# A change to a kernel

A Trainium2 kernel in raw Bass. Each change is traced through the code before it is run; then its result is given, and at the end why.

## The inputs

From the reference program:

~~~python
D_MODEL = 1024
BATCH = 1
SEQ = 256
DEPTH = 2
HEAD_DIM = 64
N_MIX_HEADS = D_MODEL // HEAD_DIM
CONV_WIDTH = D_MODEL // 4
CONV_GROUPS = CONV_WIDTH // HEAD_DIM
RET_HEADS = (N_MIX_HEADS - CONV_GROUPS) // 2
MOBA_HEADS = N_MIX_HEADS - CONV_GROUPS - RET_HEADS
RET_WIDTH = RET_HEADS * HEAD_DIM
MOBA_WIDTH = MOBA_HEADS * HEAD_DIM
IN_COLS = 4 * RET_WIDTH + 3 * MOBA_WIDTH + 3 * CONV_WIDTH
CONV_K = 3
RET_CHUNK = 128
MOBA_BLOCK = 256
MOBA_TOPK = 3
MOBA_Q_CHUNK = 16
REL_BUCKETS = 32
REL_MAX_DIST = 128
ROPE_BASE = 10000.0
D_FF = 256 * ((8 * D_MODEL // 3 + 255) // 256)
DN_ALPHA = (2.0 * DEPTH) ** 0.25
DN_BETA = (8.0 * DEPTH) ** -0.25
LN_EPS = 1e-5
F32 = jnp.float32
CTX_LEN = 256
GRID_W = 64
N_Q_HEADS = 8
N_KV_HEADS = 2
GQA_GROUP = N_Q_HEADS // N_KV_HEADS
Q_WIDTH = N_Q_HEADS * HEAD_DIM
KV_WIDTH = N_KV_HEADS * HEAD_DIM
CONV_WIDTH_2 = D_MODEL - Q_WIDTH
CONV_KERNEL = 31
IN_COLS_2 = Q_WIDTH + 2 * KV_WIDTH + 2 * CONV_WIDTH_2
Q_BLOCK = 128
def setup_inputs(seed=0):
    out = dict(first_inputs(seed))
    for name, value in second_inputs(seed + 1).items():
        if name != "x":
            out[name + "_2"] = value
    return out
def setup_inputs(seed=0):
    import zlib
    import numpy as np
    out = dict(_drawn_inputs(seed))
    spreads = {}
    factors = {'rel_bias': 3.522,
     'q_gain_2': 8.0,
     'k_gain_2': 8.0,
     'conv_b_2': 3.861,
     'ln_g_2': 4.602,
     'ln_b_2': 5.14,
     'beta_attn_2': 5.265,
     'beta_conv_2': 5.383,
     'final_g_2': 2.825}
    for name, (base, spread) in spreads.items():
        noise = np.random.default_rng([zlib.crc32(name.encode()), seed]).standard_normal(out[name].shape)
        drawn = base * np.exp(spread * noise) if base else spread * noise
        out[name] = __import__('jax').numpy.asarray(drawn.astype(out[name].dtype))
    for name, factor in factors.items():
        out[name] = (out[name] * factor).astype(out[name].dtype)
    return out
~~~

## The kernel

This version passes the check below. Parts that the changes do not touch are left out, as marked.

~~~python
from collections import namedtuple
from contextlib import ExitStack
import concourse.bass as bass
import numpy as np
from concourse import mybir
F32 = mybir.dt.float32
I32 = mybir.dt.int32
U32 = mybir.dt.uint32
ALU = mybir.AluOpType
ACT = mybir.ActivationFunctionType
AX = mybir.AxisListType.X
P = 128
D = 1024
S = 256
TT = S // P
DK = D // P
L = 2
# ... lines 18 to 35 left out
PICKS = EH * TOPK
# ... lines 37 to 39 left out
RING = 8
BESIDE = RING + TT
(SLOT_ROWS, SLOT_G, SLOT_PROJ, SLOT_KV, SLOT_W0B, SLOT_W1B, SLOT_W0A, SLOT_W1A,
 SLOT_W2A, SLOT_W2B, SLOT_W3A, SLOT_W3B) = range(12)
SLOT_FROM_TO = [(0, 72), (0, 76), (0, 76), (0, 76), (0, 256), (0, 256), (24, 256), (24, 256), (76, 256), (76, 256), (76, 256), (76, 256)]
SLOTS_OF_CHUNK = [(SLOT_W0A, SLOT_W0B), (SLOT_W1A,), (SLOT_W2A, SLOT_W2B), (SLOT_W3A, SLOT_W3B)]
PLACES = 8
Fetch = namedtuple("Fetch", ["slot", "place", "turn", "follows", "first"])
def ring_plan(n_rows):
    last, of_row, turns, in_place = [-1] * len(SLOT_FROM_TO), [], [0] * PLACES, [-1] * PLACES
    for n in range(n_rows):
        slot = min((i for i, (a, b) in enumerate(SLOT_FROM_TO) if a <= n < b), key=lambda i: (last[i], i))
        place = slot % PLACES
        of_row.append(Fetch(slot, place, turns[place], in_place[place], last[slot] < 0))
        last[slot] = in_place[place] = n
        turns[place] += 1
# ... lines 56 to 62 stand in the diff
WCOL = 4096
MODS_N, MODP, MODW = 6, 4, D // 4
MOD_SETUP, MOD_BESIDE = 2, 6
# ... lines 66 to 68 left out
PAIRED = sum((a1 - a0) * nb for a0, a1, nb in PAIRED_ROWS)
# ... lines 70 to 73 left out
PER_LAYER = ("inputs_loaded rows_loaded late_rows_loaded stored groups_done dve_step silu_ready gates_loaded stat_ready "
             "root_ready norm_ready xT_ready cols_ready proj_ready conv_in_ready rot_ready qkT_ready max_ready probs_ready "
             "probsT_ready ret_ready conv_ready conv_read pad_ready diag_ready act_in_ready act_out_ready merged_ready "
# ... lines 77 to 87 left out
    def of(self, *name):
        return self.at[name]
class Banks:
    def __init__(self, pe, banks):
        self.pe, self.banks, self.i, self.read_out = pe, banks, 0, {}
    def take(self, sem, value):
        b = self.banks[self.i % len(self.banks)]
        self.i += 1
        self.hold(b, sem, value)
# ... lines 97 to 104 left out
    def hold(self, b, sem, value):
        if b in self.read_out:
            self.pe.wait_ge(*self.read_out[b])
        self.read_out[b] = (sem, value)
class Count:
    def __init__(self):
        self.n, self.reg, self.per = 0, 0, 0
    def next(self, step=1):
        self.n += step
        return self.value()
    def value(self):
        return self.n if self.per == 0 else self.n + self.reg * self.per
    def enter(self, reg, per):
        self.reg, self.per, self.start = reg, per, self.n
    def leave(self, rounds):
        assert self.n - self.start == self.per, (self.n - self.start, self.per)
        self.n = self.start + self.per * rounds
        self.per = 0
def program(nc, A, out):
    with ExitStack() as ctx:
# ... lines 125 to 132 left out
        row_landed = [sem(f"row_landed{i}") for i in range(BESIDE)]
# ... lines 134 to 147 left out
        left_used = sem("left_used")
# ... lines 149 to 165 left out
        cs_dram = nc.dram_tensor("cs_dram", (L, P, D), F32, kind="Internal").ap()
# ... lines 167 to 174 left out
        X = sbuf("X", [P, TT, D])
# ... lines 176 to 178 left out
        ROWS = sbuf("ROWS", [P, RING, D])
        H = sbuf("H", [P, TT, D])
        ACC = sbuf("ACC", [P, TT, D])
        PROD = sbuf("PROD", [P, D])
# ... lines 183 to 192 left out
        COEF = sbuf("COEF", [P, TT, PICKS])
# ... lines 194 to 209 left out
        def dve_chain(dve, s):
            count = Count()
            def link(ins):
                ins.then_inc(s.dve_step, 1)
                dve.wait_ge(s.dve_step, count.next())
            link.count = count
            return link
        def transposes(pe, s, banks, groups, name, src, n_k, sem_, base, width=P):
# ... lines 218 to 230 left out
        def weights_in(pe, s, chunk, first=0):
            if first and chunk < WS:
                pe.wait_ge(first_loaded[chunk], 16 * first)
            else:
                pe.wait_ge(s.weights_loaded[chunk % WS], 16 * (chunk // WS + (0 if first else 1)))
# ... lines 236 to 244 left out
        def mod_rows(engine, l, who):
            engine.dma_start(MODR, mod_dram[l][who:who + 1, 0:2 * D].rearrange("o (k p) -> (o k) p", p=P)).then_inc(small_loaded, 16)
        def small_load(sp, l, who):
            mod_rows(sp, l, who)
# ... lines 249 to 260 left out
        def pair_slot(n):
            slot = ROW_AT[n].slot
            if slot < SLOT_W0B:
                return B["EARLY"][slot]
            i, half = {SLOT_W0B: (0, 1), SLOT_W1B: (1, 1), SLOT_W0A: (0, 0), SLOT_W1A: (1, 0),
                       SLOT_W2A: (2, 0), SLOT_W2B: (2, 1), SLOT_W3A: (3, 0), SLOT_W3B: (3, 1)}[slot]
# ... lines 267 to 271 left out
        def pair_in(engine, l, n):
            place = ROW_AT[n].place
            engine.wait_ge(pair_landed[place], 16 * (l * TURNS_TAKEN[place] + ROW_AT[n].turn + 1))
        def beside_slot(l, n):
            i = (l * 2 * PICKS + n) % BESIDE
            return ROWS[:, i, :] if i < RING else ACC[:, i - RING, :]
        def beside_in(engine, l, n):
# ... lines 279 to 289 stand in the diff
                ROWS[:, left_slot(i), :], None, one_by_one, bass.IndirectOffsetOnAxis(IDXV[L - 1][:, m:m + 1], 0),
            ).then_inc(row_landed[left_slot(i)], 16)
        def mod_half(g):
# ... lines 293 to 321 left out
        def mod_pe(pe, s, banks, groups, g):
            pe.wait_ge(mod_landed(g), 16 * sum(MODP if MOD_HOME[i] in PIECES else 1 for i in range(g + 1) if mod_landed(i) is mod_landed(g)))
# ... lines 324 to 336 left out
        def mod_act(act, s, groups, g):
# ... lines 338 to 343 left out
            for who in range(2):
                act.dma_start(mod_dram[l, who, i * D:(i + 1) * D].rearrange("(j n) -> j n", j=MODP), mod_rows_of(g)[who:P:32, :]
                              ).then_inc(mod_stored[g % 2], 16)
        def mod_stored_to(engine, g):
            engine.wait_ge(mod_stored[0], 32 * (g // 2 + 1))
            if g:
                engine.wait_ge(mod_stored[1], 32 * ((g + 1) // 2))
# ... lines 351 to 424 left out
        def stream_pe_in(pe, s, banks, groups, B, beside=None, first=0, turned=0):
# ... lines 426 to 447 left out
            pe.wait_ge(s.rot_ready, 1)
            transposes(pe, s, banks, groups, "qk", lambda t, k: B["QR"][:, t, k * P:(k + 1) * P], 6, s.qkT_ready, 0)
            pe.wait_ge(s.qkT_ready, 3)
        def context_mixer_pe(pe, s, banks, groups, B, beside):
# ... lines 452 to 455 left out
            for i in range(n + 3):
# ... lines 457 to 473 left out
                if i == CONV_STEP:
                    pe.wait_ge(s.conv_ready, 2)
                    banks.put_back(5)
                    for t in range(TT):
# ... lines 478 to 480 left out
                        ins.then_inc(s.groups_done, groups.mark("convT", t))
# ... lines 482 to 536 left out
        def peer_pe(pe, s, banks, groups, B, heads, first=0):
# ... lines 538 to 577 left out
        def latent_mixer_pe(pe, s, banks, groups, B, first):
# ... lines 579 to 615 left out
            def turn_conv(t):
# ... lines 617 to 619 left out
                ins.then_inc(s.groups_done, groups.mark("convT", t))
# ... lines 621 to 627 left out
            def product(name, t, c, sem, value):
# ... lines 629 to 632 left out
                b = banks.take(sem, value)
# ... lines 634 to 637 left out
            banks.hold(5, s.conv_ready, 2)
# ... lines 639 to 646 left out
            pe.wait_ge(s.conv_ready, 2)
# ... lines 648 to 656 left out
            turn_branch("Y", 0)
# ... lines 658 to 660 left out
            for c in range(2):
                product("Y", 0, c, s.mix_read, c + 1)
# ... lines 663 to 665 left out
            turn_branch("Y", 1)
            for c in range(2):
                product("Y", 1, c, s.y_read, 2 + c + 1)
# ... lines 669 to 679 left out
            for b in (2, 3):
                groups.at["left", b] = banks.read_out[b]
# ... lines 682 to 705 left out
            return {4: lambda: queries(0, 2), 6: lambda: key_scores(0, 2), 8: second_turn, 12: lambda: second_product(0),
                    18: lambda: second_product(1), 24: lambda: queries(0, 3), 27: lambda: key_scores(0, 3), 33: lambda: turn_h(1),
                    37: lambda: queries(1, 0), 44: lambda: queries(0, 4), 48: lambda: key_scores(0, 4), 54: lambda: queries(1, 1),
                    62: lambda: queries(1, 2), 70: lambda: queries(1, 3), 80: lambda: key_scores(1, 0), 83: lambda: key_scores(1, 1),
# ... lines 710 to 716 stand in the diff
            for c in range(0 if first else WS):
                name, o, n = CHUNKS2[c]
                sp.dma_start(wslot(c, DK, n), wview(name, l, o, n)).then_inc(s.weights_loaded[c], 16)
            def gates():
                for i in range(3):
                    sp.dma_start(B["ROW"][i], m[:, (2 + i) * D:(3 + i) * D].to_broadcast([P, D])).then_inc(s.gates_loaded, 16)
            def late_chunk(c):
                name, o, n = CHUNKS2[c]
                sp.dma_start(wslot(c % WS, DK, n), wview(name, l, o, n)).then_inc(s.weights_loaded[c % WS], 16)
            if beside:
                beside(late_chunk, gates)
# ... lines 728 to 736 stand in the diff
                    late_chunk(c)
            sp.wait_ge(s.rot_ready, 1)
            for c in range(2):
                sp.dma_start(B["KEYS"].rearrange("p (h c d) -> p h c d", h=EH, c=2)[:, :, c, :],
                             A["peer_keys_2"][l][:, c].rearrange("h k d -> k h d")).then_inc(s.late_rows_loaded, 16)
# ... lines 742 to 761 left out
        def stream_act_in(act, s, groups, B, nk, beside=None, left=False, turned=0, rooted=0):
# ... lines 763 to 769 left out
            for j in range(8):
# ... lines 771 to 773 left out
                if left and j == 0:
                    act.wait_ge(left_used, 2)
                nc.scalar.activation(B["U"][:, j, :], PS[:, b, 0:S], ACT.Identity if j < 4 else ACT.Sigmoid
                                     ).then_inc(s.conv_in_ready, 1)
            if beside:
                beside(0)
# ... lines 780 to 787 left out
        def context_mixer_act(act, s, groups, B, beside):
# ... lines 789 to 797 left out
            for i in range(n + 2):
                if i - 1 in MOD_STEPS:
                    beside(1 + MOD_STEPS.index(i - 1))
                if i == CONV_STEP - 1:
                    act.wait_ge(s.groups_done, groups.of("conv"))
                    nc.scalar.activation(B["U"][:, 3, :], PS[:, 5, 0:S], ACT.Identity, bias=B["COLC"][:, 3, TAPS2:TAPS2 + 1]).then_inc(s.conv_ready, 1)
                if i == CONV_STEP + 1:
                    root(act, s, TT, 3, 1.0, 0)
                if i == n:
                    act.wait_ge(s.act_in_ready, 1)
                    nc.scalar.activation(B["Y"], B["Y"], ACT.Silu).then_inc(s.act_out_ready, 1)
# ... lines 809 to 824 left out
            for t in range(TT):
                for c in range(2):
                    b = bank("y", c, t)
                    nc.scalar.activation(H[:, t, c * 512:(c + 1) * 512], PS[:, b, :], ACT.Copy, scale=ri[:, 0, t:t + 1]).then_inc(s.y_read, 1)
# ... lines 829 to 836 left out
            for t in range(TT):
# ... lines 838 to 843 left out
                if t == 0:
                    beside(MOD_BETWEEN)
# ... lines 846 to 868 left out
        def latent_mixer_act(act, s, groups, B, left):
# ... lines 870 to 884 left out
            def silu(t):
                act.wait_ge(s.act_in_ready, t + 1)
                nc.scalar.activation(B["Y"][:, t, :], B["Y"][:, t, :], ACT.Silu).then_inc(s.act_out_ready, 1)
            def branch_turned(name, t):
                b = bank("catT", name, t)
                k0, beta = {"O": (0, TAPS2 + 1), "Y": (4, TAPS2 + 2)}[name]
# ... lines 891 to 899 left out
            nc.scalar.activation(B["U"][:, 3, :], PS[:, 5, 0:S], ACT.Identity, bias=B["COLC"][:, 3, TAPS2:TAPS2 + 1]).then_inc(s.conv_ready, 1)
# ... lines 901 to 910 left out
            branch_turned("O", 0)
            branch_turned("Y", 0)
            silu(1)
# ... lines 914 to 920 stand in the diff
            exps(12)
            probs_turned(10)
            branch_turned("Y", 1)
            root(act, s, 1, 5, 1.0 / D, 1)
            for c in range(2):
                b = bank("product", "Y", 1, c)
                nc.scalar.copy(H[:, 1, c * 512:(c + 1) * 512], PS[:, b, :]).then_inc(s.y_read, 1)
            for g in range(2):
                b = bank("keys", g)
                nc.scalar.copy(B["KPT"][:, 4 * g:4 * g + 4, :].rearrange("p h k -> p (h k)"), PS[:, b, :]
                               ).then_inc(s.keysT_ready, 1)
            exps(13)
# ... lines 933 to 938 stand in the diff
            copy_h(s, 0)
            exps(14)
            probs_turned(12)
# ... lines 942 to 951 left out
            def second_scores(u):
                if u == 0:
                    act.wait_ge(s.scaled_rows_used, LAST_USE[SLOT_ROWS] + 1)
# ... lines 955 to 961 left out
        def copy_h(s, t):
            nc.scalar.copy(h_of(t), H[:, t, :]).then_inc(s.h_copied, 1)
        def softmax_act(act, s, B, t, h0, h1, searched):
            act.wait_ge(s.act_in_ready, searched)
            e = B["EI"][:, 2 + t, h0 * TOPK:h1 * TOPK]
            nc.scalar.activation(e, e, ACT.Exp).then_inc(s.act_out_ready, 1)
        def diag(k):
            side = (CT if k < 16 else XT)[:].rearrange("p k s -> p (k s)")
# ... lines 970 to 976 stand in the diff
                        last = L * 2 * PICKS - LEFT - 1
                        pool.wait_ge(beside_used, last - (last - left_slot(i)) % BESIDE + 1)
                    left_fetch(i)
            pool.wait_ge(s.cols_ready, 1)
            for k in range(TAPS2):
# ... lines 982 to 987 stand in the diff
                ins.then_inc(s.stat_ready, 1)
                cur["stat"] += 1
# ... lines 990 to 1005 left out
        def stream_dve_stat(dve, norms, SRC, t):
            statistic, _, _, sum_squares = norms
            statistic(sum_squares(lambda _: SRC[:, t, :], D, 1))
        def stream_dve_norm(dve, s, norms, B, SRC, t):
            r = norms[1](t, 1)
            nc.vector.tensor_scalar(CT_tok(B)[:, t, :], SRC[:, t, :], r[:, 0:1], None, ALU.mult).then_inc(s.norm_ready, 1)
# ... lines 1012 to 1017 left out
        def stream_dve_head(dve, s, norms, groups, B, SRC, t):
            stream_dve_stat(dve, norms, SRC, t)
# ... lines 1020 to 1040 stand in the diff
            link(nc.vector.memset(B["PAD"][:, :, HALO + S:S + 2 * HALO], 0.0))
            dve.wait_ge(s.proj_ready, 4)
            q = B["PROJ"][:, :, 0:640].rearrange("p t (h d) -> p t h d", h=10)
# ... lines 1044 to 1082 left out
            dve.sem_inc(s.rot_ready, 1)
# ... lines 1084 to 1087 left out
        def taps_for(s, link, B):
            def tap_step(k):
# ... lines 1090 to 1097 left out
                else:
                    ins.then_inc(s.conv_ready, 1)
            return tap_step
        def context_mixer_dve(dve, s, link, norms, groups, B, SRC):
            statistic, inverse, inverse_root, sum_squares = norms
            tap_step = taps_for(s, link, B)
            n, nk = TT * QH, S
            def conv_norm(step):
                if step == 0:
                    for t in range(TT):
                        dve.wait_ge(s.groups_done, groups.of("convT", t))
                        link(nc.vector.bn_stats(B["BN"][:, t, 0:6], PS[:, groups.at["convT", t, "bank"], :]))
                        link(nc.vector.bn_aggr(B["BN"][:, t, 6:8], B["BN"][:, t, 0:6]))
                    statistic(nc.vector.tensor_copy(st[:, 1, 0:TT], B["BN"][:, :, 7]))
                elif step == 1:
                    r = inverse(3, TT)
                    for t in range(TT):
                        nc.vector.tensor_scalar(B["Y"][:, t, :], PS[:, groups.at["convT", t, "bank"], :], B["BN"][:, t, 6:7], r[:, t:t + 1],
                                                ALU.subtract, ALU.mult).then_inc(s.conv_read, 1)
                else:
                    dve.wait_ge(s.conv_read, TT)
                    link(nc.vector.tensor_tensor(B["Y"], B["Y"], LNR[:, 0:1, :].to_broadcast([P, TT, CW2]), ALU.mult))
                    nc.vector.tensor_tensor(B["Y"], B["Y"], LNR[:, 1:2, :].to_broadcast([P, TT, CW2]), ALU.add).then_inc(s.act_in_ready, 1)
# ... lines 1121 to 1129 left out
            statistic(sum_squares(lambda t: B["Y"][:, t, :], CW2))
# ... lines 1131 to 1146 left out
            for t in range(TT):
                dve.wait_ge(s.y_read, 2 * t + 2)
                for c in range(2):
                    dve.wait_ge(s.groups_done, groups.of("mix", c, t))
                    cols = slice(c * 512, (c + 1) * 512)
                    nc.vector.scalar_tensor_tensor(H[:, t, cols], PS[:, groups.at["mix", c, t, "bank"], :], o_scale[:, t:t + 1],
                                                   H[:, t, cols], ALU.mult, ALU.add).then_inc(s.mix_read, 1)
                dve.wait_ge(s.mix_read, 2 * t + 2)
                link(nc.vector.tensor_tensor(H[:, t, :], H[:, t, :], B["ROW"][0], ALU.mult))
                nc.vector.tensor_tensor(SRC[:, t, :], SRC[:, t, :], H[:, t, :], ALU.add).then_inc(s.merged_ready, 1)
                dve.wait_ge(s.merged_ready, 2 + t)
# ... lines 1158 to 1164 stand in the diff
                dve.wait_ge(s.groups_done, groups.of("score", i))
                nc.vector.tensor_reduce(B["NMAX"][:, i:i + 1], PS[:, groups.at["score", i, "bank"], 0:2 * S], AX, ALU.max,
                                        negate=True).then_inc(s.max_ready, 1)
            def conv_stat(t):
                dve.wait_ge(s.groups_done, groups.of("convT", t))
                link(nc.vector.bn_stats(B["BN"][:, t, 0:6], PS[:, groups.at["convT", t, "bank"], :]))
                link(nc.vector.bn_aggr(B["BN"][:, t, 6:8], B["BN"][:, t, 0:6]))
            def conv_norm(t, r):
                nc.vector.tensor_scalar(B["Y"][:, t, :], PS[:, groups.at["convT", t, "bank"], :], B["BN"][:, t, 6:7], r[:, t:t + 1],
                                        ALU.subtract, ALU.mult).then_inc(s.conv_read, 1)
                dve.wait_ge(s.conv_read, t + 1)
                link(nc.vector.tensor_tensor(B["Y"][:, t, :], B["Y"][:, t, :], LNR[:, 0, :], ALU.mult))
                nc.vector.tensor_tensor(B["Y"][:, t, :], B["Y"][:, t, :], LNR[:, 1, :], ALU.add).then_inc(s.act_in_ready, 1)
# ... lines 1178 to 1188 left out
            def add_product(name, t, c, scale):
                dve.wait_ge(s.groups_done, groups.of("product", name, t, c))
                dve.wait_ge(s.y_read, 2 * t + c + 1)
                cols = slice(c * 512, (c + 1) * 512)
                nc.vector.scalar_tensor_tensor(H[:, t, cols], PS[:, groups.at["product", name, t, c, "bank"], :], scale,
                                               H[:, t, cols], ALU.mult, ALU.add).then_inc(s.mix_read, 1)
            def onto_x(t):
                nc.vector.tensor_tensor(SRC[:, t, :], SRC[:, t, :], H[:, t, :], ALU.add).then_inc(s.merged_ready, 1)
                dve.wait_ge(s.merged_ready, 2 * t + 2)
            def scaled_h(t, i):
                r = inverse(i, 1)
                link(nc.vector.scalar_tensor_tensor(H[:, t, :], SRC[:, t, :], r[:, 0:1], B["ROW"][2], ALU.mult, ALU.mult))
            def shifted_h(t):
                nc.vector.tensor_tensor(H[:, t, :], H[:, t, :], B["ROW"][1], ALU.add).then_inc(s.h_ready, 1)
# ... lines 1203 to 1216 left out
            conv_norm(1, r)
            maximum(11)
            dve.wait_ge(s.act_out_ready, 1)
# ... lines 1220 to 1236 stand in the diff
                merge_heads(1)
                link(squares(B["O"][:, 1, :], 6, 0))
            def second_stat():
                dve.wait_ge(s.act_out_ready, 2)
                statistic(squares(B["Y"][:, 1, :], 6, 1))
# ... lines 1242 to 1244 left out
            def second_gate():
                dve.wait_ge(s.mix_read, 4)
                link(nc.vector.scalar_tensor_tensor(H[:, 1, :], H[:, 1, :], ri[:, 0, 1:2], B["ROW"][0], ALU.mult, ALU.mult))
            def second_x():
                onto_x(1)
                statistic(squares(SRC[:, 1, :], 7, 0))
            return {"key": lambda: maximum(15)}, {
                2: second_heads, 3: second_stat, 7: second_ratio, 16: lambda: add_product("O", 1, 0, ri[:, 0, 2:3]),
                22: lambda: add_product("O", 1, 1, ri[:, 0, 2:3]), 23: second_gate, 24: second_x,
                29: lambda: scaled_h(1, 7), 30: lambda: shifted_h(1)}
        def search_for(dve, s, link, B, heads, latent, silus):
# ... lines 1256 to 1309 left out
            def search_pairs(t, h0, h1):
# ... lines 1311 to 1314 left out
                first = tv[:, :, 0, :].rearrange("p h (k o) -> p h k o", o=1)
# ... lines 1316 to 1358 left out
                nc.vector.tensor_tensor(ei, B["BV"][:, these], B["BV"][:, these, 0:1].to_broadcast([P, n, TOPK]), ALU.subtract
                                        ).then_inc(s.act_in_ready, 1)
# ... lines 1361 to 1370 left out
        with ExitStack() as ph:
# ... lines 1372 to 1416 left out
            def bias_act(act):
# ... lines 1418 to 1422 left out
                act.dma_start(bias_dram[:, 0:5 * NB], AR[:, 6 * D:6 * D + 5 * NB]).then_inc(s.stored, 16)
                act.dma_start(bias_dram[:, 5 * NB:6 * NB], HANK[5]).then_inc(s.stored, 16)
# ... lines 1425 to 1440 left out
            def setup_act(act):
# ... lines 1442 to 1449 left out
                act.dma_start(rel_dram.ap(), RELT).then_inc(s.stored, 16)
# ... lines 1451 to 1489 left out
            def context_pe(pe):
# ... lines 1491 to 1496 left out
                def beside(banks, i):
# ... lines 1498 to 1504 left out
            def context_sp(sp):
                s, groups = layers[1], of_context
                setup_sp(sp)
                def beside(late_chunk, gates):
# ... lines 1509 to 1530 left out
                sp.dma_start(cx_dram, CXF).then_inc(s.stored, 16)
                sp.wait_ge(s.h_ready, TT)
                mod_load_piece(sp, 6, 2)
                sp.wait_ge(s.stored, 16)
# ... lines 1535 to 1541 left out
                sp.dma_start(X[:], x_dram).then_inc(x_loaded, 16)
                sp.wait_ge(s.groups_done, groups.of("ps", TT - 1, 1, 1))
                sp.wait_ge(layers[0].stored, 16)
# ... lines 1545 to 1560 left out
                sp.wait_ge(layers[0].stored, 3 * 16)
# ... lines 1562 to 1566 left out
            def context_act(act):
                s, groups = layers[1], of_context
                def beside(i):
# ... lines 1570 to 1573 left out
                context_mixer_act(act, s, groups, BC, beside)
# ... lines 1575 to 1581 left out
            def context_dve(dve):
# ... lines 1583 to 1587 left out
                norms = norm_steps(dve, s, link)
                for t in range(TT):
                    stream_dve_stat(dve, norms, CX, t)
                    dve.wait_ge(s.stat_ready, t + 1)
                for t in range(TT):
                    stream_dve_norm(dve, s, norms, BC, CX, t)
                context_dve_cols(dve)
                dve.wait_ge(layers[0].stored, 16)
                stream_dve_in(dve, s, link, norms, groups, BC, CX, 0, False, 0, turned=TT)
                context_mixer_dve(dve, s, link, norms, groups, BC, CX)
# ... lines 1598 to 1608 left out
        with ExitStack() as ph:
# ... lines 1610 to 1637 left out
            def ups_before(l, slot):
                return l * len(range(slot, PAIRS, UPS))
# ... lines 1640 to 1644 left out
            PROJ_CH = [(o, min(512, QKV1 - o)) for o in range(0, QKV1, 512)]
            CONV_CH = [(QKV1, 512), (QKV1 + 512, 256)]
            IN_CH = PROJ_CH + CONV_CH
            NPC = len(PROJ_CH)
            EARLY, TURNED, PER_HEAD, LATE = 42, 6, 2, 24
            DOTS = [8, 12, 12]
            SUMS = [[15] * 8, [13] * 3 + [12] * 5]
            BEHIND = 2
            PROJ_ORDER = [(c, t) for t in range(TT) for c in range(3)] + [(c, t) for c in range(3, NPC) for t in range(TT)]
            TURNS = {0: 0, 2: 1}
            of_first = [Groups() for _ in range(L)]
            def first_pe(pe):
                for l in range(L):
# ... lines 1658 to 1670 left out
                    for i, (c, t) in enumerate(PROJ_ORDER):
                        n = PROJ_CH[c][1]
                        if i in TURNS:
# ... lines 1674 to 1676 left out
                            for j in range(2):
                                b = banks.take(s.xT_ready, u * 2 + j + 1)
                                for k in range(4):
                                    o = (4 * j + k) * P
                                    ins = nc.tensor.transpose(PS[:, b, k * P:(k + 1) * P], X[:, u, o:o + P], ident)
# ... lines 1682 to 1703 left out
                    pe.wait_ge(s.rot_ready, 1)
# ... lines 1705 to 1757 left out
                    pe.wait_ge(s.conv_ready, 1)
# ... lines 1759 to 1810 left out
            def first_sp(sp):
                for l in range(L):
# ... lines 1813 to 1817 left out
                    else:
                        sp.wait_ge(cleared, 2)
                        sp.wait_ge(layers[0].stored, 16)
# ... lines 1821 to 1848 left out
                    if l == L - 1:
                        sp.wait_ge(s.act_in_ready, MOBA_H)
# ... lines 1851 to 1871 left out
                    if l == 0:
                        sp.wait_ge(beside_used, 2 * PICKS)
                        sp.dma_start(cs_dram[l], PROD[:]).then_inc(s.stored, 16)
            def first_act(act):
# ... lines 1876 to 1883 left out
                def h_in_psum(l):
                    if l:
                        act.wait_ge(layers[l - 1].down_read, 2 * TT)
                    nc.scalar.copy(PS[:, 6:8, :].rearrange("p n d -> p (n d)"), H[:, l, :]).then_inc(layers[l].h_copied, 1)
                for l in range(L):
# ... lines 1889 to 1907 left out
                    act.wait_ge(s.rot_ready, 1)
# ... lines 1909 to 1952 left out
            def first_dve(dve):
# ... lines 1954 to 1956 left out
                for l in range(L):
# ... lines 1958 to 1963 left out
                    taken = {"dots": 0, "sums": 0}
# ... lines 1965 to 1970 left out
                    def sums(n):
                        for m in range(taken["sums"], taken["sums"] + n):
                            slot, coef, total = beside_slot(l, PICKS + m), COEF[:, 0, m:m + 1], H[:, 0, :] if l else PROD[:]
                            beside_in(dve, l, PICKS + m)
                            if m == 0:
                                nc.vector.tensor_scalar(total, slot, coef, None, ALU.mult).then_inc(beside_used, 1)
                            else:
                                dve.wait_ge(beside_used, 2 * PICKS * l + PICKS + m)
                                nc.vector.scalar_tensor_tensor(total, slot, coef, total, ALU.mult, ALU.add).then_inc(beside_used, 1)
# ... lines 1980 to 1993 left out
                    ins.then_inc(s.rot_ready, 1)
                    dots(TURNED, in_psum)
                    dve.wait_ge(s.conv_in_ready, 6)
                    dve.wait_ge(s.rot_ready, 1)
# ... lines 1998 to 2007 left out
                    nc.vector.tensor_tensor(CT[:, 6:8, :], CT[:, 6:8, :], CONV[:, 0:2, :], ALU.mult).then_inc(s.conv_ready, 1)
# ... lines 2009 to 2030 left out
                    def scores(i):
# ... lines 2032 to 2036 left out
                        ins.then_inc(s.act_in_ready, 1)
                        dve.wait_ge(s.act_in_ready, i + 1)
# ... lines 2039 to 2061 left out
                    def norm(t, halves, i, rows):
# ... lines 2063 to 2074 left out
                        nc.vector.tensor_tensor(X[:, t, :], X[:, t, :], PROJ[:, 1, rows:rows + D], ALU.add).then_inc(s.h_ready, 1)
# ... lines 2076 to 2130 left out
            def first_pool(pool):
                for l in range(L):
                    fetches = 2 * PICKS - (LEFT if l else 0)
                    for n in range(fetches):
# ... lines 2135 to 2142 left out
                        if n == PICKS + 40:
                            pool.wait_ge(layers[l].groups_done, of_first[l].of("mix", 1, TT - 1))
                            if l:
                                pool.wait_ge(layers[0].stored, 16)
# ... lines 2147 to 2152 left out
                        ).then_inc(row_landed[(l * 2 * PICKS + n) % BESIDE], 16)
# ... lines 2154 to 2175 left out
        def keys_pe_turn(pe, s, banks, groups):
            pe.wait_ge(s.rot_ready, 2)
            transposes(pe, s, banks, groups, "kT", lambda t, k: KD[:, t, k].rearrange("p c d -> p (c d)"), KVH, s.qkT_ready, 3)
        def keys_sp(sp, s, B):
            sp.wait_ge(s.picks_ready, TT * EH)
            sp.wait_ge(s.stored, 16)
# ... lines 2182 to 2202 left out
        def keys_dve(dve, s, link, groups, B, statistic, inverse, step):
# ... lines 2204 to 2227 left out
            else:
# ... lines 2229 to 2232 left out
                ins.then_inc(s.rot_ready, 1)
# ... lines 2234 to 2243 left out
        with ExitStack() as ph:
            B = stream_buffers(ph, True)
            SCALE = B["SCALE"]
            FG = sbuf("FG", [P, D], at=ph)
            of_layer = [Groups() for _ in range(L)]
            def latent_pe(pe):
                for l in range(L):
# ... lines 2251 to 2260 left out
                    stream_pe_in(pe, s, banks, groups, B, first=L + 2 + l, turned=l)
                    later = latent_mixer_pe(pe, s, banks, groups, B, L + 2 + l)
                    for b in (4, 5):
                        banks.hold(b, s.sums_added, 1)
                    for n in range(TT * PICKS):
                        if n in later:
                            later[n]()
# ... lines 2268 to 2296 left out
            def latent_sp(sp):
                for l in range(L):
                    s, groups = layers[l], of_layer[l]
                    def before():
                        if l == 0:
                            sp.wait_ge(beside_used, L * 2 * PICKS - LEFT)
# ... lines 2303 to 2309 stand in the diff
                        keys_sp(sp, s, B)
                    if l + 1 < L:
                        sp.wait_ge(s.rot_ready, 2)
# ... lines 2313 to 2317 left out
                sp.dma_start(FG[:], A["final_g_2"].rearrange("(o n) -> o n", o=1).to_broadcast([P, D])).then_inc(final_loaded, 16)
                for t in range(TT):
                    sp.wait_ge(final_ready, t + 1)
                    sp.dma_start(out_dram[:, t, :], X[:, t, :]).then_inc(out_stored, 16)
# ... lines 2322 to 2325 left out
            def latent_act(act):
                for l in range(L):
                    s, groups = layers[l], of_layer[l]
                    stream_act_in(act, s, groups, B, 2 * S, left=l == 0, turned=1)
                    later = latent_mixer_act(act, s, groups, B, l == 0)
# ... lines 2331 to 2334 left out
                    for n in range(TT * PICKS):
                        t, m = divmod(n, PICKS)
                        if n in later:
                            later[n]()
# ... lines 2339 to 2362 left out
                        nc.scalar.activation(COEF[:, t, one], DOT[:, t, one], ACT.Copy, scale=WGT[:, t, one]).then_inc(s.coef_ready, 1)
# ... lines 2364 to 2366 left out
                        nc.scalar.activation(SCALE[:, n % NSCALE, :], ident, ACT.Copy, scale=COEF[:, t, one]).then_inc(s.scale_ready, 1)
                root(act, layers[L - 1], 1, 9, 1.0 / D, 1)
            links, norms = [], []
            def latent_dve_head(dve, t):
                if t == 0:
                    dve.wait_ge(cleared, 3)
                    links.extend(dve_chain(dve, s) for s in layers)
                    norms.extend(norm_steps(dve, s, link) for s, link in zip(layers, links))
                dve.wait_ge(layers[1].h_ready, TT + t + 1)
                stream_dve_head(dve, layers[0], norms[0], of_layer[0], B, X, t)
            def latent_dve(dve):
                def final(t):
                    r = norms[L - 1][1](8 + t, 1)
                    if t == 0:
                        dve.wait_ge(final_loaded, 16)
                    nc.vector.scalar_tensor_tensor(X[:, t, :], X[:, t, :], r[:, 0:1], FG[:], ALU.mult, ALU.mult).then_inc(final_ready, 1)
                for l in range(L):
# ... lines 2384 to 2390 stand in the diff
                        (search_keys, search_pairs)[step](t, h, h + 1)
                    def onto_stream(t):
                        dve.wait_ge(s.rows_loaded, 16)
# ... lines 2394 to 2396 left out
                        nc.vector.tensor_tensor(X[:, t, :], X[:, t, :], ACC[:, t, :], ALU.add).then_inc(s.sums_added, 1)
                        dve.wait_ge(s.sums_added, t + 1)
                    search(0, 0)
                    within["key"]()
                    search(0, 1)
                    for n in range(TT * PICKS):
# ... lines 2403 to 2408 left out
                        if n in later:
                            later[n]()
# ... lines 2411 to 2418 left out
                        if l + 1 == L and n == FINAL_STAT:
                            stream_dve_stat(dve, norms[l], X, 0)
                        if l + 1 == L and n == FINAL_NORM:
                            final(0)
                        if l + 1 < L and n == NEXT_STAT:
                            dve.wait_ge(cleared, 4)
                            stream_dve_stat(dve, norms[l + 1], X, 0)
                        if l + 1 < L and n == NEXT_NORM:
                            stream_dve_norm(dve, layers[l + 1], norms[l + 1], B, X, 0)
# ... lines 2428 to 2432 left out
                stream_dve_stat(dve, norms[L - 1], X, 1)
                final(1)
            def latent_pool(pool):
# ... lines 2436 to 2442 stand in the diff
                            **{i: [(s.groups_done, groups.of("pq", 1, 1))] for i in (SLOT_W2A, SLOT_W2B)},
                            **{i: [(s.groups_done, groups.of("pq", 1, 3))] for i in (SLOT_W3A, SLOT_W3B)}}
                    for n in range(TT * PICKS):
# ... lines 2446 to 2453 left out
                        if fetch.first:
                            for which, count in free[fetch.slot]:
# ... lines 2456 to 2555 left out
~~~

## The check

Each version is built for the chip and then run in the instruction-level simulator with its race detector on. The run must end, and the outputs must be finite and agree with the reference within bounds. A version can fail by a data race, a semaphore race, a deadlock, NaN or inf, wrong values, a read of memory that it has not written, or a refusal by the build. The simulator fills memory that was never written with NaN and refuses most reads of bytes that still belong to an earlier tile.

## Change 1, to the kernel above

~~~diff
--- before.py
+++ after.py
@@ -56,7 +56,10 @@
     return of_row, turns, last
 ROW_AT, TURNS_TAKEN, LAST_USE = ring_plan(256)
 NSCALE = 4
-LEFT = 26
+LEFT = 34
+LEFT_LATE = 16
+LEFT_EARLY = LEFT - LEFT_LATE
+LATE_SLOTS = 4
 FOUND = [(0, 0, 1), (0, 1, 2)] + [(t, 2 * q, 2 * q + 2) for t in range(TT) for q in range(4) if t + q]
 UPS = 3
 WS = 4
@@ -279,11 +282,13 @@
             n += l * 2 * PICKS
             engine.wait_ge(row_landed[n % BESIDE], 16 * (n // BESIDE + 1))
         def left_slot(i):
+            if i >= LEFT_EARLY:
+                return (i - LEFT_EARLY) % LATE_SLOTS
             return i if i < RING else 2 + (i - RING) % (RING - 2)
         def left_in(engine, i):
             slot = left_slot(i)
             beside = (L * 2 * PICKS - LEFT - 1 - slot) // BESIDE + 1
-            engine.wait_ge(row_landed[slot], 16 * (beside + (1 if i < RING else 2 + (i - RING) // (RING - 2))))
+            engine.wait_ge(row_landed[slot], 16 * (beside + sum(left_slot(j) == slot for j in range(i + 1))))
         def left_fetch(i):
             m = PICKS - LEFT + i
             nc.gpsimd.indirect_dma_start(
@@ -710,7 +715,7 @@
                     86: lambda: key_scores(1, 2), 89: lambda: key_scores(1, 3)}
         def CT_tok(B):
             return CT[:].rearrange("p k s -> p (k s)").rearrange("p (t d) -> p t d", t=TT)
-        def stream_sp(sp, s, groups, B, l, who, beside=None, first=0, left=False, before=None):
+        def stream_sp(sp, s, groups, B, l, who, beside=None, first=0, before=None):
             m = mod_dram[l][who:who + 1]
             if not first:
                 small_load(sp, l, who)
@@ -728,9 +733,6 @@
             else:
                 before()
                 gates()
-                if left:
-                    sp.wait_ge(left_used, LEFT)
-                    sp.dma_start(cs_dram[L - 1], H[:, 0, :]).then_inc(s.stored, 16)
                 for c in range(4, 8):
                     last = {4: ("proj", 0, 1), 5: ("proj", 1, 1), 6: ("u", 3), 7: ("u", 7)}[c]
                     sp.wait_ge(s.groups_done, groups.of(*last))
@@ -914,7 +916,7 @@
             root(act, s, 2, 4, 1.0 / CW2, 1)
             act.wait_ge(s.y_scale_ready, 1)
             if left:
-                act.wait_ge(s.stored, 16)
+                act.wait_ge(left_used, LEFT_EARLY)
             for c in range(2):
                 b = bank("product", "O", 0, c)
                 nc.scalar.activation(H[:, 0, c * 512:(c + 1) * 512], PS[:, b, :], ACT.Copy, scale=ri[:, 0, 0:1]).then_inc(s.y_read, 1)
@@ -933,6 +935,8 @@
             probs_turned(11)
             h_turned(0)
             queries_in(0, 0)
+            if left:
+                act.wait_ge(left_used, LEFT)
             scores_in(0, 0)
             for b in (2, 3):
                 act.wait_ge(*groups.at["left", b])
@@ -970,7 +974,7 @@
             return side[:, (k % 16) * P:(k % 16 + 1) * P]
         def stream_pool(pool, s, groups, B, left=False):
             if left:
-                for i in range(LEFT):
+                for i in range(LEFT_EARLY):
                     if i >= RING:
                         pool.wait_ge(left_used, i - RING + 3)
                     else:
@@ -982,6 +986,12 @@
                 if k in (0, 16):
                     pool.wait_ge(s.groups_done, groups.of(*{0: ("xT", TT - 1, 1), 16: ("u", 7)}[k]))
                 nc.gpsimd.tensor_scalar(diag(k), ident, B["COLC"][:, 3, k:k + 1], None, ALU.mult).then_inc(s.diag_ready, 1)
+            if left:
+                pool.wait_ge(s.groups_done, groups.of("convT", TT - 1))
+                for i in range(LEFT_EARLY, LEFT):
+                    if i >= LEFT_EARLY + LATE_SLOTS:
+                        pool.wait_ge(left_used, i - LATE_SLOTS + 1)
+                    left_fetch(i)
         def norm_steps(dve, s, link):
             cur = {"stat": 0}
             def statistic(ins):
@@ -1020,21 +1030,21 @@
             if t == 0:
                 stream_dve_cols(dve, s, groups, B)
             stream_dve_norm(dve, s, norms, B, SRC, t)
+        def left_sums(dve, i0, i1):
+            for i in range(i0, i1):
+                m = PICKS - LEFT + i
+                left_in(dve, i)
+                if i:
+                    dve.wait_ge(left_used, i)
+                nc.vector.scalar_tensor_tensor(H[:, 0, :] if i < LEFT_EARLY - 1 else FG[:], ROWS[:, left_slot(i), :], COEF[:, 0, m:m + 1],
+                                               H[:, 0, :] if i < LEFT_EARLY else FG[:], ALU.mult, ALU.add).then_inc(left_used, 1)
         def stream_dve_in(dve, s, link, norms, groups, B, SRC, l, latent, stage, left=False, turned=0):
             statistic, inverse, inverse_root, sum_squares = norms
-            def left_sums():
-                for i in range(LEFT):
-                    m = PICKS - LEFT + i
-                    left_in(dve, i)
-                    if i:
-                        dve.wait_ge(left_used, i)
-                    nc.vector.scalar_tensor_tensor(H[:, 0, :], ROWS[:, left_slot(i), :], COEF[:, 0, m:m + 1], H[:, 0, :], ALU.mult, ALU.add
-                                                   ).then_inc(left_used, 1)
             for t in range(TT):
                 if t >= turned:
                     stream_dve_head(dve, s, norms, groups, B, SRC, t)
             if left:
-                left_sums()
+                left_sums(dve, 0, LEFT_EARLY)
             dve.wait_ge(gains_loaded, 16 * 4 * (stage + 1))
             link(nc.vector.tensor_scalar(GAIN[:, 0, :], GAIN[:, 0, :], HD ** -0.5, None, ALU.mult))
             nc.vector.memset(B["PAD"][:, :, 0:HALO], 0.0)
@@ -1158,7 +1168,13 @@
                 r = inverse_root(1, sum_squares(lambda _: SRC[:, t, :], D, 1))
                 link(nc.vector.scalar_tensor_tensor(H[:, t, :], SRC[:, t, :], r[:, 0:1], B["ROW"][2], ALU.mult, ALU.mult))
                 nc.vector.tensor_tensor(H[:, t, :], H[:, t, :], B["ROW"][1], ALU.add).then_inc(s.h_ready, 1)
-        def latent_mixer_dve(dve, s, link, norms, groups, B, SRC):
+        def latent_mixer_dve(dve, s, link, norms, groups, B, SRC, left):
+            taken = Count()
+            def late_left(n):
+                if left:
+                    i = LEFT_EARLY + taken.value()
+                    left_sums(dve, i, i + n)
+                    taken.next(n)
             statistic, inverse, _, _ = norms
             tap_step = taps_for(s, link, B)
             def maximum(i):
@@ -1220,17 +1236,22 @@
             statistic(squares(B["Y"][:, 0, :], 4, 1))
             dve.wait_ge(s.gates_loaded, 16 * 3)
             link(nc.vector.tensor_scalar(B["ROW"][2], B["ROW"][2], 1.0, None, ALU.add))
+            late_left(4)
             r = inverse(4, 2)
             dve.sem_inc(s.y_scale_ready, 1)
             maximum(12)
-            for c in range(2):
-                add_product("Y", 0, c, r[:, 1:2])
+            late_left(5)
+            add_product("Y", 0, 0, r[:, 1:2])
+            late_left(2)
+            add_product("Y", 0, 1, r[:, 1:2])
             dve.wait_ge(s.mix_read, 2)
             link(nc.vector.tensor_tensor(H[:, 0, :], H[:, 0, :], B["ROW"][0], ALU.mult))
             onto_x(0)
             statistic(squares(SRC[:, 0, :], 5, 0))
+            late_left(1)
             scaled_h(0, 5)
             shifted_h(0)
+            late_left(4)
             maximum(13)
             maximum(14)
             def second_heads():
@@ -2303,7 +2324,10 @@
                         else:
                             sp.wait_ge(layers[0].sums_added, TT)
                     sp.wait_ge(cleared, 3 + l)
-                    stream_sp(sp, s, groups, B, l, 0, first=1, left=l == 0, before=before)
+                    stream_sp(sp, s, groups, B, l, 0, first=1, before=before)
+                    if l == 0:
+                        sp.wait_ge(left_used, LEFT)
+                        sp.dma_start(cs_dram[L - 1], FG[:]).then_inc(s.stored, 16)
                     sp.wait_ge(s.h_ready, TT)
                     sp.dma_start(B["ROW"][2], mod_dram[l][0:1, 5 * D:6 * D].to_broadcast([P, D])).then_inc(s.rows_loaded, 16)
                     if l == 0:
@@ -2384,7 +2408,7 @@
                     s, groups, link = layers[l], of_layer[l], links[l]
                     statistic, inverse = norms[l][0:2]
                     stream_dve_in(dve, s, link, norms[l], groups, B, X, l, True, 1 + l, left=l == 0, turned=TT - l)
-                    within, later = latent_mixer_dve(dve, s, link, norms[l], groups, B, X)
+                    within, later = latent_mixer_dve(dve, s, link, norms[l], groups, B, X, l == 0)
                     search_keys, search_pairs, softmax_tail = search_for(dve, s, link, B, HEADS2, True, TT)
                     def search(head, step):
                         t, h = divmod(head, EH)
@@ -2436,7 +2460,7 @@
                 for l in range(L):
                     s, groups = layers[l], of_layer[l]
                     stream_pool(pool, s, groups, B, left=l == 0)
-                    free = {SLOT_ROWS: [(s.conv_ready, 2)], SLOT_G: [(s.rot_ready, 1), (s.act_in_ready, TT)],
+                    free = {SLOT_ROWS: [(s.conv_ready, 2), *([(left_used, LEFT)] if l == 0 else [])], SLOT_G: [(s.rot_ready, 1), (s.act_in_ready, TT)],
                             SLOT_PROJ: [(s.rot_ready, 1), (s.groups_done, groups.of("keys", 1))], SLOT_KV: [(s.rot_ready, 1)],
                             SLOT_W0B: [(s.groups_done, groups.of("product", "Y", 1, 0))], SLOT_W1B: [(s.groups_done, groups.of("product", "Y", 1, 1))],
                             SLOT_W0A: [(s.groups_done, groups.of("product", "O", 1, 0))], SLOT_W1A: [(s.groups_done, groups.of("product", "O", 1, 1))],
~~~

### Trace

Step 1. Hunks in order.
- Constants: `LEFT` goes from 26 to 34, split into `LEFT_EARLY` 18 and `LEFT_LATE` 16, with `LATE_SLOTS` 4.
- `left_slot` and `left_in`: late rows go to ROWS slots 0 to 3, and the `row_landed` count becomes a sum.
- `stream_sp`: loses its store of H[:,0] to `cs_dram`.
- `latent_mixer_act`: waits for `left_used` 18 instead of `stored` 16 before it writes H[:,0], and for 34 before `scores_in(0, 0)`.
- `stream_pool`: fetches 18 rows early and 16 after the diags.
- `left_sums`: moves out, and from i=17 writes FG.
- `latent_mixer_dve`: five or so `late_left` calls.
- `latent_sp`: stores FG to `cs_dram` after `stream_sp`.
- `latent_pool`: SLOT_ROWS is also gated by `left_used` 34.

Step 2. Early slots. i=0..7 use slots 0..7. i=8..17 use 2,3,4,5,6,7,2,3,4,5. The Pool waits `left_used, i - RING + 3`: at i=8 that is 3, so sum 2 (slot 2) is done. At i=14 it is 9, so sum 8 (slot 2) is done. At i=17 it is 12, so sum 11 (slot 5) is done. Each refill follows its reader.

Step 3. Late slots. i=18,19,20,21 use 0,1,2,3, then the pattern repeats, and i=33 uses (33-18)%4 = 3. The wait for i>=22 is `i - LATE_SLOTS + 1`: i=22 waits 19, so sum 18 (slot 0) is done; i=27 waits 24, so sum 23 (slot 1) is done; i=33 waits 30, so sum 29 (slot 3) is done. The refills agree.

Step 4. Are slots 0 to 3 free at i=18..21? Their last early readers are sums 0, 1, 14 and 15. The Pool has only `groups.of("convT", TT - 1)`. The PE waits `s.conv_ready, 2` in its mixer. One increment comes from ACT's U[:,3] activation and the other from `tap_step` on DVE, which is issued after `left_sums(dve, 0, 18)`. Sum 16 starts only after `dve.wait_ge(left_used, 16)`, so sums up to 15 had finished before the taps began. That chain closes the reuse by a completion rather than by issue order.

Step 5. What else lives there? `if left and j == 0: act.wait_ge(left_used, 2)` precedes the write of `B["U"]`, which suggests that U lies over slots 0 and 1: 8 x 256 floats is exactly two rows. U's last printed readers are the PE's conv turns, and the Pool waits for the second of them. SLOT_ROWS was free at `conv_ready` 2, which convT follows. The aliases themselves stand in left-out lines. ACT's new wait before `scores_in(0, 0)` covers the next printed suspected writer. Where `KPT` and the queries lie is not printed.

Step 6. Landing counts. The last first-phase row is 512-34-1 = 477. For slot 0, `(477 - 0) // 10 + 1` = 48, which matches n = 0, 10, ..., 470. i=0 then waits 16*49 and i=18 waits 16*50, since j=0 and j=18 match. i=22 waits 16*51. Two DMAs are never in flight on one slot's semaphore: i=22 is issued after sum 18, which itself waited for its row. The Trainium skill on DMA asks for one semaphore per in-flight slot, and that is kept.

Step 7. The accumulator. i=16 reads and writes H[:,0]. i=17 satisfies `i < LEFT_EARLY` for the input and fails `i < LEFT_EARLY - 1` for the output, so it reads H and writes FG. i=18 reads and writes FG. Each sum waits for the previous `left_used`, which is needed because the Trainium skill on VectorE says that its pipeline drain does not make a same-engine read after write safe. FG is fully written before it is read. The operands are SBUF fp32 rows with a [P,1] scalar, the same form as before.

Step 8. H[:,0]. ACT overwrites it after `left_used` 18, when sum 17 has read it. DVE's `add_product` waits for `y_read`. The removed `stored` wait protected a DMA read of H, which no longer exists.

Step 9. FG against other users. The store waits `left_used, LEFT`, so the sum is complete. The load of `final_g_2` comes after the loop, and on SP `keys_sp` waits `s.stored, 16` before that, so the store has finished. `def left_sums` stands before FG is assigned in `program`, but it runs later, so the name resolves. Bytes of an earlier phase under FG: DVE has waited `cleared, 3` and `layers[1].h_ready` of the last tile before it gets there. What lay at those bytes is not printed.

Step 10. Trip counts and cycles. `late_left` takes 4+5+2+1+4 = 16, and `taken.value()` gives 0,4,9,11,12, so the sums run to i=33. For a cycle: DVE's late sums need Pool fetches, which need convT and `left_used`. DVE reaches the first late sum after the conv statistics, so convT is already done. ACT's wait for 34 stands after the `y_read` copies that DVE needs for `add_product("Y", 0, c)`. The last late sum comes before `maximum(13)` and needs nothing from ACT past that wait. SP's wait for 34 comes before its `h_ready` wait, and DVE reaches 34 before its second `shifted_h`. No cycle is formed.

Step 11. COEF and indices. The late sums read COEF[:,0,112..127]. ACT rewrites `COEF[:, t, one]` in the row loop, after its own `left_used, LEFT` wait. Later pair fetches into SLOT_ROWS wait for 34 as well.

Step 12. The first phase with 34. The Pool fetches 256-34 = 222 rows for l=1, that is 94 sums. `SUMS[1]` is 13*3+12*5 = 99, and `range(taken["sums"], taken["sums"] + n)` has no bound. Would DVE wait for row 478, which is never fetched? Against the old 102 the list already fell 3 short, and `SUMS[0]` makes 120 of 128, so something in the left-out call lines fits the list to the number of rows. Whether it also cuts the list down at 94 is not printed. If it does not, row 478 belongs to slot 478%10 = 8, in ACC, which no left fetch fills, and the run would hang. This stays open.

Step 13. Weighing. No printed line shows a fault. The riskiest new access is the late fetch into slots 0 to 3, which `pool.wait_ge(s.groups_done, groups.of("convT", TT - 1))` closes. The open danger is the `SUMS` total of 99 against 94, which would be a hang. The forecast is a pass, with that hang as the main alternative.

Verdict before the run: it passes the check (chance of passing: 62 in 100).

### Result

The version deadlocked.

~~~text
DeadlockException: Deadlock detected!
simulate(): machine quiescent with 40 timeline(s) still parked — deadlock:
  core 0 I-14869: parked on SemWait { wait: SyncWait { sync_type: semaphore, id: 110, ant_name: Some("row_landed8"), wait_mode: sem_ge_imm, wait_value: Some(768), wait_reg: None }, receive_overhead_ns: 11 }
  core 0 I-20481: parked on SemWait { wait: SyncWait { sync_type: semaphore, id: 141, ant_name: Some("left_used"), wait_mode: sem_ge_imm, wait_value: Some(3), wait_reg: None }, receive_overhead_ns: 8 }
  core 0 I-3026: parked on SemWait { wait: SyncWait { sync_type: semaphore, id: 245, ant_name: Some("hidden_ready_1"), wait_mode: sem_ge_imm, wait_value: Some(10), wait_reg: None }, receive_overhead_ns: 29 }
[cut]
~~~

## Trying a fix

Step 12 left this hang open. `row_landed8` at 768 is 16 * 48, hence row 478, which the 222 fetches never bring. `SUMS[1]` must shrink with `LEFT`; lowering each entry by one gives 91, keeping the old remainder of three before 94.

~~~diff
--- before.py
+++ after.py
@@ -1670,5 +1670,5 @@
             EARLY, TURNED, PER_HEAD, LATE = 42, 6, 2, 24
             DOTS = [8, 12, 12]
-            SUMS = [[15] * 8, [13] * 3 + [12] * 5]
+            SUMS = [[15] * 8, [12] * 3 + [11] * 5]
             BEHIND = 2
             PROJ_ORDER = [(c, t) for t in range(TT) for c in range(3)] + [(c, t) for c in range(3, NPC) for t in range(TT)]
~~~

The listed sums now end at 91, so they need no row past 477. The three remaining sums fit a left-out closing call, whether it takes a fixed three or computes the remainder. The risk is a second fault behind the hang: late rows in slots 0 to 3 may meet an alias, or FG may lie over bytes still in use. The printed waits speak for a pass. Chance of passing: 77 in 100.

The patched version passed the check.

The run confirms that the shorter list ends the hang and that no later fault stops the check; the patched version was not run on a chip. The patch cures the fault and gives up no part of the change: `LEFT` stays 34. That left-out lines take the three sums that remain is a guess, which the pass bears out without showing their form.

## Why change 1 failed

The rule comes from the code: a wait for a row needs a fetch that is issued, so the sums that a pass runs may not exceed the rows that `first_pool` fetches for them. Before the change the list of 99 stood against 102; after it, against 94. The loop `range(taken["sums"], taken["sums"] + n)` has no bound of its own, and the left fetches use only slots 0 to 7. A chip would hang too, since the Trainium skill on debugging hangs lists unsatisfiable semaphore waits as a cause (not run).

The trace in hindsight. Step 12 reached the fault but left it open, leaning on "something in the left-out call lines fits the list to the number of rows", and step 13 forecast a pass. The printed lists lay below their totals, 120 of 128 and 99 of 102, so neither had needed cutting before; a call that makes up a shortfall need not cut an excess. The printed loop takes `n` as given, and the diff leaves `SUMS` alone while `LEFT` takes away 8 rows.

Step 13's "No printed line shows a fault" was too strong: the 222 fetches, the list of 99 and the loop with no bound pointed to the hang, though the calls of `sums` were not printed. Step 10's "No cycle is formed" covered the latent phase; the hang is a first-phase wait that no fetch could meet, not a cycle. The slot, landing-count and accumulator arithmetic of steps 2, 3, 6 and 7 recounts correctly.

To carry over. When a change moves rows from one phase to another by a constant such as `LEFT`, compare every hand-written consumption list, here `SUMS[1]`, with the new number fetched. A list that exceeds it, where neither the loop nor its caller cuts it and no other fetch raises that slot's semaphore, waits for a row that no fetch brings, and hangs.
